# A change to a kernel

A Trainium2 kernel in raw Bass. Each change is traced through the code before it is run; then its result is given, and at the end why.

## The inputs

From the reference program:

~~~python
D_MODEL = 1024
BATCH = 1
SEQ = 256
DEPTH = 1
N_MOD = 6
EPS = 1e-6
GM_CHUNK = 128
GM_HEAD = 128
GM_GROUPS = D_MODEL // GM_HEAD
GM_WIDTH = GM_GROUPS * GM_HEAD
SSM_INNER = 2 * D_MODEL
SSM_HEAD_DIM = 64
SSM_HEADS = SSM_INNER // SSM_HEAD_DIM
SSM_GROUPS = 8
SSM_STATE = 128
SSM_CONV = 4
SSM_CHUNK = 128
CONV_DIM = SSM_INNER + 2 * SSM_GROUPS * SSM_STATE
D_FF = 4 * D_MODEL
IN_SIZES = (GM_WIDTH, GM_WIDTH, SSM_INNER, CONV_DIM, SSM_HEADS, D_MODEL, D_MODEL)
IN_WIDTH = sum(IN_SIZES)
MOBA_HEAD_DIM = 64
MOBA_HEADS = (D_MODEL // 2) // MOBA_HEAD_DIM
MOBA_WIDTH = MOBA_HEADS * MOBA_HEAD_DIM
MOBA_BLOCK = 256
MOBA_TOPK = 3
Q_BLOCK = 128
GLA_HEADS = 4
GLA_VAL_DIM = (D_MODEL // 2) // GLA_HEADS
GLA_KEY_DIM = GLA_VAL_DIM // 2
GLA_VWIDTH = GLA_HEADS * GLA_VAL_DIM
GLA_KWIDTH = GLA_HEADS * GLA_KEY_DIM
GLA_GATE_RANK = 16
GLA_GATE_TAU = 16.0
GLA_CHUNK = 64
MIX_WIDTH = MOBA_WIDTH + GLA_VWIDTH
D_FF_2 = 256 * ((8 * D_MODEL // 3 + 255) // 256)
CONV_WIDTH = 3
def setup_inputs(seed=0):
    out = dict(first_inputs(seed))
    for name, value in second_inputs(seed + 1).items():
        if name != "x":
            out[name + "_2"] = value
    return out
def setup_inputs(seed=0):
    import zlib
    import numpy as np
    out = dict(_drawn_inputs(seed))
    spreads = {}
    factors = {'gm_norm_w': 8.0,
     'gm_bs': 3.605,
     'conv_b': 8.0,
     'd_skip': 5.008,
     'ssm_norm_w': 4.883,
     'attn_norm_g_2': 3.033,
     'b_gate_2': 2.853,
     'gla_norm_g_2': 6.55,
     'ffn_norm_g_2': 3.97,
     'conv_b_2': 4.075,
     'final_norm_g_2': 2.848}
    for name, (base, spread) in spreads.items():
        noise = np.random.default_rng([zlib.crc32(name.encode()), seed]).standard_normal(out[name].shape)
        drawn = base * np.exp(spread * noise) if base else spread * noise
        out[name] = jnp.asarray(drawn.astype(out[name].dtype))
    for name, factor in factors.items():
        out[name] = (out[name] * factor).astype(out[name].dtype)
    return out
~~~

## The kernel

This version passes the check below. Parts that the changes do not touch are left out, as marked.

~~~python
from contextlib import ExitStack, contextmanager
import concourse.bass as bass
from concourse import mybir
ALU = mybir.AluOpType
ACT = mybir.ActivationFunctionType
AX_X = mybir.AxisListType.X
F32 = mybir.dt.float32
F32R = mybir.dt.float32r
U32 = mybir.dt.uint32
P = 128
T = 256
TT = T // P
D = 1024
KT = D // P
EPS = 1e-6
NT = 4
SLOTS = 4
GROUPS_SGU = 8
HEADS = 32
SSD_GROUPS = 8
# ... lines 21 to 23 left out
GLA_HEADS = 4
# ... lines 25 to 34 left out
STAGES = [("v", 2, 1), ("u", 2, 1), ("xbc", 8, 1), ("zg", 8, 1), ("gm", 2, 1), ("ssm", 2, 2), ("out", 2, 1),
          ("ff1", 8, 1), ("ff2", 2, 4), ("in2", 6, 1), ("out2", 2, 1), ("up", 11, 1), ("down", 2, 3)]
GROUP, _g = {}, 0
for _name, _c, _n in STAGES:
    GROUP[_name] = _g
    _g += _c * _n
# ... lines 41 to 47 stand in the diff
FIRST_ORDER = [0, 1, 4, 5, 8, 9, 2, 3, 6, 7, 10, 11]
PE_MOD = 2
N_HALF = 6
# ... lines 51 to 77 left out
def two_blocks(nc, panels, x_t, cols_d, square_d, ws_t, bs_rows, wdt_d, wglr_d, wgu_d, rope_d, levels_d, neg_d, out):
    with ExitStack() as ctx:
        def at(name, kb, shape, dt=F32):
            return nc.alloc_sbuf_tensor_at(name, [P] + shape, dt, offset=16896 + int(kb * 1024))
        def sem(name):
            return ctx.enter_context(nc.semaphore(name))
# ... lines 84 to 87 left out
        xres = at("xres", 48, [KT, T])
        act_hi = at("act_hi", 56, [KT, T], F32R)
        act_lo = at("act_lo", 64, [KT, T], F32R)
# ... lines 91 to 125 left out
        gqk = at("gqk", 84, [4, T])
# ... lines 127 to 130 left out
        scores_t = at("scores_t", 104, [3, GLA_HEADS, P])
        glog = at("glog", 110, [2, T])
        glr_sb = nc.alloc_sbuf_tensor_at("glr_sb", [16, T], F32, offset=16896 + 112 * 1024)
# ... lines 134 to 136 left out
        rope_c = at("rope_c", 127, [2, NT, T])
        rope_s = at("rope_s", 164, [NT, T])
        og_stat = at("og_stat", 200.5, [2, GLA_HEADS * TT])
# ... lines 140 to 148 stand in the diff
        square = at("square", 178.25, [4, P])
        ones = at("ones", 180.25, [P])
        avg_d = at("avg_d", 180.75, [P])
# ... lines 152 to 156 left out
        zero8 = at("zero8", 182.6875, [8])
# ... lines 158 to 166 left out
        wglr = at("wglr", 191.5, [KT, 16])
        wglr_hi = at("wglr_hi", 192.5, [KT, 16], F32R)
        wglr_lo = at("wglr_lo", 193.5, [KT, 16], F32R)
# ... lines 170 to 174 left out
        stat = at("stat", 204.875, [4, TT])
        small = at("small", 204.5, [96])
        exp_a = at("exp_a", 205, [HEADS])
        junk = at("junk", 205.25, [16])
        upto, after, ident, turn = (square[:, i, :] for i in range(4))
        proj_ps = ctx.enter_context(nc.psum_tensor("proj_ps", [P, 2, NT * T], F32))
        aux = ctx.enter_context(nc.psum_tensor("aux", [P, 4, 512], F32))
# ... lines 182 to 186 left out
        used = sem("used")
        evac_act = sem("evac_act")
        evac_dve = sem("evac_dve")
        names = {
            "SP or GpSimd or ACT loads": "cols_in wdt_in early_in sgu_in late_in",
# ... lines 192 to 198 stand in the diff
            "SSD": "stg_ok upto_ok xw_ok cin_ok t_mm cb_mm seg_mm cum_mm st_mm y_mm xdt_ok cbm_ok m_ok y_ok "
                   "btok_ok decay_ok ecum_ok state_ok",
            "gated group norm": "silu_z sig_ok g_ok g2_ok gsq_ok gs_mm gs_ok grt_ok gdiag_ok grow_mm yb_f yb_h yb0_ok yb_ok",
            "mixers' sum": "mix_f mix_h mix_ok",
            "first MLP": "sq_ok ffhi_ok ff_ok",
            "GLA": "glr_mm glr_ok gate_mm gx_abs gx_exp gx_u gx_ln gx_inv lev_d lev_e lev_x lev_mm lev_ok "
# ... lines 205 to 208 left out
            "a register's wait was carried (read by nobody)": "settled",
        }
        S = {n: sem(n) for line in names.values() for n in line.split()}
        def col(name, k=0, n=1):
            return cols[:, COL[name] + k:COL[name] + k + n]
# ... lines 214 to 217 left out
        def _(sp):
# ... lines 219 to 222 left out
            def load_mod(half, rs):
                for r in rs:
                    for a in range(2):
                        dst = mod_first[:, half * KT + 2 * r:half * KT + 2 * r + 2, 512 * a:512 * a + 512]
# ... lines 227 to 234 left out
            def load_mod_pair(rg, first, par, s):
                free(rg, s)
                k, n = 2 * par + s // 2, 512 * (s % 2)
                pair = panels[bass.ds(first * SLOTS + (N_MOD_FIRST + k), 2, step=2 * SLOTS), :, n:n + 512]
# ... lines 239 to 278 left out
        def _(pool):
            step = Steps(pool, S["pool_step"])
# ... lines 281 to 356 left out
        def _(act):
            def split_hi(g, s, rg=None):
                rg = landed_group(g) if rg is None else rg
                act.wait_ge(landed[s], rg * 16 + 16)
                need(act, used, g * SLOTS + (s + 1 - SLOTS))
                nc.scalar.copy(w_hi[:, s, :], raw[:, s, :]).then_inc(hi_done, 1)
            def split_all(g, rg=None):
                for s in range(SLOTS):
                    split_hi(g, s, rg)
            def evac(dst, g, par, func=ACT.Copy):
                act.wait_ge(used, g * SLOTS + SLOTS)
                if not isinstance(g, int):
                    settle(act)
                src = proj_ps[:, par].rearrange("p (n t) -> p n t", n=dst.shape[1])
                if func == ACT.Copy:
                    return nc.scalar.copy(dst, src).then_inc(evac_act, 1)
                return nc.scalar.activation(dst, src, func).then_inc(evac_act, 1)
            def squares(ks, res=None, weight=None):
                for k in ks:
                    if res is None:
                        act.wait_ge(x_in[k // 4], 16)
                    else:
                        act.wait_ge(S["res_ok"], res + k + 1)
# ... lines 380 to 385 stand in the diff
                if src is None:
                    act.wait_ge(S["ms_mm"], n + 1)
                nc.scalar.activation(stat[:, 0], aux[:, 2, 0:TT] if src is None else src, ACT.Sqrt, bias=eps[:]
                                     ).then_inc(S["rt_done"], 1)
            def norm_hi(a, shift, beside, ks=range(KT)):
                for k in ks:
                    act.wait_ge(S["nrm_t"], KT * a + k + 1)
                    nc.scalar.activation(act_hi[:, k], tmp_a[:, k], ACT.Identity, bias=shift(k)).then_inc(S["nrm_hi"], 1)
                    beside(k)
            def ahead(g):
                return lambda k: split_hi(g, SLOTS - 1) if k == 3 else None
            act.wait_ge(S["cols_in"], 16)
            act.wait_ge(S["ready"], N_READY)
            nc.scalar.activation(silu_c[:], col("c", 0, 8), ACT.Silu).then_inc(S["c_ready"], 1)
            nc.scalar.activation(exp_a[:], col("a_log", 0, HEADS), ACT.Exp).then_inc(S["exp_a_ok"], 1)
            act.wait_ge(S["wdt_in"], 16)
            nc.scalar.copy(wdt_hi[:], wdt[:]).then_inc(S["narrow_hi_ok"], 1)
            squares(range(KT))
            act.wait_ge(S["ms_mm"], 1)
            nc.scalar.activation(flat(diag[:]), aux[:, 2, 0:T], ACT.Sqrt, bias=eps[:]).then_inc(S["rt_done"], 1)
# ... lines 406 to 426 left out
            nc.scalar.activation(small[:, 2:4], small[:, 0:2], ACT.Sqrt, bias=eps[:], scale=1.0 / D).then_inc(S["v_rt"], 1)
            split_hi(3, 2)
            split_hi(3, 3)
            act.wait_ge(used, 2 * N_HALF)
            nc.scalar.activation(u_sb[:, 0:4], aux[:, 2:4].rearrange("p a (n t) -> p (a n) t", n=2), ACT.Gelu_apprx_tanh
                                 ).then_inc(evac_act, 1)
            xbc0 = GROUP["xbc"]
            act.wait_ge(S["dt_abs"], 1)
            nc.scalar.activation(dts[:, 5], dts[:, 4], ACT.Exp, scale=-1.0).then_inc(S["dt_exp"], 1)
# ... lines 436 to 438 left out
            split_hi(xbc0, 1)
            act.wait_ge(S["dt_ok"], 1)
            nc.scalar.copy(a_hi[:], dts[:, 1]).then_inc(S["a_hi_ok"], 1)
            act.wait_ge(S["wend_mm"], 1)
            nc.scalar.activation(dts[:, 2, 0], aux[:, 1, 0:HEADS], ACT.Exp).then_inc(S["wend_ok"], 1)
            split_hi(xbc0, 2)
            split_hi(xbc0, 3)
            evac(u_sb[:, 4:8], GROUP["u"] + 1, 1, ACT.Gelu_apprx_tanh)
# ... lines 447 to 455 stand in the diff
            for c in range(8):
                for s in range(SLOTS - 1):
                    split_hi(GROUP["xbc"] + c + 1, s)
                    if c >= 1 and s == 1:
                        conv_silu(c - 1)
                if c == 0:
                    act.wait_ge(S["sgu_y"], 2)
                    nc.scalar.copy(ya_hi[:], u_sb[:]).then_inc(S["sgu_hi"], 1)
                act.wait_ge(used, (GROUP["xbc"] + c) * SLOTS + SLOTS)
# ... lines 465 to 470 left out
            nc.scalar.copy(ones_r[:], ones[:]).then_inc(S["sums_ok"], 1)
# ... lines 472 to 534 left out
            for j in range(2):
# ... lines 536 to 538 left out
                nc.scalar.copy(act_hi[:, 4 * j:4 * j + 4], zg[:, 16 + 4 * j:20 + 4 * j]).then_inc(S["mix_h"], 1)
# ... lines 540 to 548 left out
            def ff1_step(c, par):
                split_all(c + (GROUP["ff1"] + 1), c + (landed_group(GROUP["ff1"]) + 1))
                evac(relu_sb[:, par].rearrange("p (n t) -> p n t", n=NT), c + GROUP["ff1"], par, ACT.Relu)
                act.wait_ge(S["sq_ok"], c + 1)
                settle(act)
                nc.scalar.copy(ff_hi[:, bass.ds(c * NT, NT), :], sq_sb[:, par].rearrange("p (n t) -> p n t", n=NT)
                               ).then_inc(S["ffhi_ok"], 1)
            with act.Fori(0, 4) as i:
                ff1_step(i * 2, 0)
                ff1_step(i * 2 + 1, 1)
# ... lines 559 to 591 stand in the diff
            split_hi(i2 + 2, 1)
            act.wait_ge(S["gx_u"], 1)
            nc.scalar.activation(glog[:], gt[:, 2], ACT.Ln).then_inc(S["gx_ln"], 1)
            act.wait_ge(S["gx_ln"], 1)
            nc.scalar.activation(og2[:, 0:2], glog[:], ACT.Exp, scale=-1.0).then_inc(S["gx_inv"], 1)
            split_hi(i2 + 2, 2)
            split_hi(i2 + 2, 3)
            evac(q_sb[:], i2 + 1, 1)
# ... lines 600 to 609 left out
            def moba_exp(w):
                act.wait_ge(S["max_ok"], w + 1)
                n = 4 if w < 2 else 2
                for h in range(n):
                    part = prob[:, w, h * (512 // n):(h + 1) * (512 // n)]
                    last = nc.scalar.activation(part, part, ACT.Exp, bias=small[:, 32 + 4 * w + h:33 + 4 * w + h], scale=0.125,
# ... lines 616 to 620 left out
            def moba_high(half):
                act.wait_ge(S["ym_mm"], half + 1)
                nc.scalar.copy(flat(mix_hi[:, 4 + 2 * half:6 + 2 * half]), aux[:, 2 + half]).then_inc(S["ym_h"], 1)
            for w in range(2 * SLOTS):
# ... lines 625 to 632 left out
                if w == 1:
                    act.wait_ge(S["og_ms"], 1)
                    nc.scalar.activation(og_stat[:, 0], proj_ps[:, 0, 0:GLA_HEADS * TT], ACT.Sqrt, bias=eps[:]).then_inc(S["og_rt"], 1)
# ... lines 636 to 639 left out
                if w == 2:
                    act.wait_ge(S["gla_f"], 1)
                    nc.scalar.copy(mix_hi[:, 0:4], og[:]).then_inc(S["gla_h"], 1)
# ... lines 643 to 674 stand in the diff
                if j == 1:
                    root_table()
                squares(range(4 * j, 4 * j + 4), RES_DOWN)
            root(4)
        @block.vector
        def _(dve):
            step = Steps(dve, S["dve_step"])
            tt, ts, stt = nc.vector.tensor_tensor, nc.vector.tensor_scalar, nc.vector.scalar_tensor_tensor
            def split_lo(g, s):
                dve.wait_ge(hi_done, g * SLOTS + (s + 1))
                tt(out=w_lo[:, s, :], in0=raw[:, s, :], in1=w_hi[:, s, :].bitcast(F32), op=ALU.subtract).then_inc(taken, 1)
            def split_all(g):
                for s in range(SLOTS):
                    split_lo(g, s)
            def mod_panel(src, k, done, count, first=0):
                c_k = silu_c[:, k:k + 1]
                if k == first:
                    ts(out=mod_acc[:], in0=src, scalar1=c_k, scalar2=0.0, op0=ALU.mult, op1=ALU.add).then_inc(done, 1)
# ... lines 693 to 714 left out
            def inverse(n, dst):
                dve.wait_ge(S["rt_done"], n + 1)
                step(nc.vector.reciprocal(dst, stat[:, 0]))
            def broadcast(n, src, wait=True):
                tt(out=diag[:], in0=spread(ident, 1, TT), in1=spread(src, 2, P), op=ALU.mult).then_inc(S["rs_done"], 1)
                if wait:
                    dve.wait_ge(S["rs_mm"], n)
            rs_ps = aux[:, 3, 0:T]
            def norm_apply(a, scale, shift, beside, ks=range(KT), rs=rs_ps):
                for pair in ks[::2]:
                    for k in (pair, pair + 1):
                        stt(out=tmp_a[:, k], in0=xres[:, k], scalar=scale(k), in1=rs, op0=ALU.mult,
                            op1=ALU.mult).then_inc(S["nrm_t"], 1)
                    for k in (pair, pair + 1):
                        dve.wait_ge(S["nrm_hi"], KT * a + k + 1)
                        dve.wait_ge(S["nrm_t"], KT * a + k + 1)
                        stt(out=act_lo[:, k], in0=tmp_a[:, k], scalar=shift(k), in1=act_hi[:, k].bitcast(F32),
                            op0=ALU.add, op1=ALU.subtract).then_inc(S["nrm_lo"], 1)
# ... lines 733 to 738 stand in the diff
                step(stt(out=small_part, in0=small_part, scalar=-1.0, in1=inverse_u, op0=ALU.mult, op1=ALU.mult))
                step(tt(out=ln, in0=ln, in1=small_part, op=ALU.add))
            def add_residual(par, nts, gate=None, j=None):
                for nt in nts:
                    k = 4 * (par if j is None else j) + nt
                    src = proj_ps[:, par, nt * T:nt * T + T]
                    if gate is None:
                        last = tt(out=xres[:, k], in0=xres[:, k], in1=src, op=ALU.add)
                    else:
                        last = stt(out=xres[:, k], in0=src, scalar=modc[:, gate + k:gate + k + 1], in1=xres[:, k],
                                   op0=ALU.mult, op1=ALU.add)
                    last.then_inc(S["res_ok"], 1)
# ... lines 751 to 756 left out
            nc.vector.memset(zero8[:], 0.0).then_inc(S["ready"], 1)
# ... lines 758 to 822 left out
            tt(out=a_lo[:], in0=dts[:, 1], in1=a_hi[:].bitcast(F32), op=ALU.subtract).then_inc(S["a_parts_ok"], 1)
# ... lines 824 to 826 left out
            dve.wait_ge(evac_act, EVAC_XBC)
            for g in range(GROUPS_SGU):
                if g % 2 == 0:
                    dve.wait_ge(S["sgu_mm"], g // 2 + 1)
                last = stt(out=sgu_t[:, g].rearrange("p (c i) -> p c i", c=TT),
                           in0=aux[:, g // 2, (g % 2) * T:(g % 2) * T + T].rearrange("p (c i) -> p c i", c=TT),
                           scalar=col("gm_norm_w", g), in1=spread(bs_sb[:, g], 1, TT), op0=ALU.mult, op1=ALU.add)
# ... lines 834 to 840 stand in the diff
                    for nt in tiles:
                        out = acc[:, c % 2, nt, back:T]
                        if n == 0 and pair == 0:
                            dve.wait_ge(first_tap, c + 1)
                        elif n == 0:
# ... lines 846 to 852 stand in the diff
                earlier_taps(c, pair, conv_acc, 4, lambda k, j: col("conv_w", 4 * k + j), S["tap_act"], EVAC_XBC,
                             S["tap_dve"], S["conv_done"])
            for c in range(9):
# ... lines 856 to 859 left out
                if c == 0:
                    dve.wait_ge(S["sgu_hi"], 1)
                    dve.wait_ge(S["sgu_y"], 2)
                    tt(out=ya_lo[:], in0=u_sb[:], in1=ya_hi[:].bitcast(F32), op=ALU.subtract).then_inc(S["sgu_done"], 1)
# ... lines 864 to 914 left out
            for q in range(4):
                dve.wait_ge(S["grow_mm"], q + 1)
                for k in range(4 * q, 4 * q + 4):
                    last = stt(out=xbc[:, k], in0=xbc[:, k], scalar=col("ssm_norm_w", k),
# ... lines 919 to 948 left out
            dve.wait_ge(used, (GROUP["out"] + 2) * SLOTS)
            add_residual(1, (2, 3), 16)
            split_lo(GROUP["ff1"], 2)
            dve.wait_ge(S["res_ok"], RES_OUT + KT)
# ... lines 953 to 955 left out
            def ff1_step(c, par):
                split_all(c + (GROUP["ff1"] + 1))
                dve.wait_ge(evac_act, c + (EVAC_FF1 + 1))
                tt(out=sq_sb[:, par], in0=relu_sb[:, par], in1=relu_sb[:, par], op=ALU.mult).then_inc(S["sq_ok"], 1)
                dve.wait_ge(S["ffhi_ok"], c + 1)
                tt(out=ff_lo[:, bass.ds(c * NT, NT), :], in0=sq_sb[:, par].rearrange("p (n t) -> p n t", n=NT),
                   in1=ff_hi[:, bass.ds(c * NT, NT), :].bitcast(F32), op=ALU.subtract).then_inc(S["ff_ok"], 1)
# ... lines 963 to 965 left out
            step(tt(out=small[:, 88:96], in0=col("final_norm_w", 0, KT), in1=col("attn_g", 0, KT), op=ALU.mult))
            for g in range(4):
# ... lines 968 to 982 stand in the diff
            tt(out=stat[:, 3], in0=stat[:, 3], in1=stat[:, 2], op=ALU.mult).then_inc(S["ratio_ok"], 1)
# ... lines 984 to 997 stand in the diff
                step(last)
            dve.wait_ge(S["gate_mm"], 1)
            for t in range(2):
# ... lines 1001 to 1006 stand in the diff
            dve.wait_ge(S["gx_exp"], 1)
            ts(out=gt[:, 2], in0=gt[:, 1], scalar1=1.0, scalar2=None, op0=ALU.add).then_inc(S["gx_u"], 1)
            split_lo(i2 + 2, 1)
# ... lines 1010 to 1013 left out
            step(stt(out=gt[:, 0], in0=og[:, 0:2], scalar=0.0, in1=glog[:], op0=ALU.min, op1=ALU.subtract))
# ... lines 1015 to 1017 left out
            for t in range(2):
                last = nc.vector.tensor_tensor_scan(out=glog[:, t], data0=gt[:, 1, t], data1=gt[:, 0, t], initial=0.0,
# ... lines 1020 to 1028 left out
            def level_pick(l):
# ... lines 1030 to 1037 left out
                for t in range(TT):
                    last = nc.vector.copy_predicated(
# ... lines 1040 to 1089 left out
            for w in range(2 * SLOTS):
                if w == 2:
                    dve.wait_ge(S["og_row"], 1)
                    step(tt(out=og[:], in0=og[:], in1=proj_ps[:, 0].rearrange("p (n t) -> p n t", n=GLA_HEADS), op=ALU.mult))
                    for h in range(GLA_HEADS):
                        last = stt(out=og[:, h], in0=og[:, h], scalar=col("gla_g", h), in1=gr_sb[:, h], op0=ALU.mult, op1=ALU.mult)
                    last.then_inc(S["gla_f"], 1)
                if w == 3:
                    dve.wait_ge(S["gla_f"], 1)
                    dve.wait_ge(S["gla_h"], 1)
                    tt(out=mix_lo[:, 0:4], in0=og[:], in1=mix_hi[:, 0:4].bitcast(F32), op=ALU.subtract).then_inc(S["gla_ok"], 1)
                if w < UNITS:
                    moba_max(w)
                split_lo(i2 + 6 + w // SLOTS, w % SLOTS)
                if w == 1:
                    dve.wait_ge(S["og_rt"], 1)
                    step(nc.vector.reciprocal(og_stat[:, 1], og_stat[:, 0]))
                    tt(out=og2[:].rearrange("p h (t i) -> p (h t) i", t=TT), in0=spread(ident, 1, GLA_HEADS * TT),
                       in1=spread(og_stat[:, 1], 2, P), op=ALU.mult).then_inc(S["og_diag"], 1)
                if w < UNITS:
                    moba_normalise(w)
# ... lines 1111 to 1129 stand in the diff
            def glu_low(c):
                dve.wait_ge(S["glu_h"], c + 1)
                part = slice(2 * c, 2 * c + 2)
                tt(out=glu_lo[:, part, :], in0=glu_sb[:, c % 2], in1=glu_hi[:, part, :].bitcast(F32),
# ... lines 1134 to 1149 stand in the diff
            add_residual(1, range(NT), j=0)
            for g in range(3, 5):
                split_all(GROUP["down"] + g + 1)
            dve.wait_ge(S["bank_done"], 4)
            add_residual(0, (0, 1), j=1)
            dve.wait_ge(used, (GROUP["down"] + 6) * SLOTS)
            add_residual(0, (2, 3), j=1)
            dve.wait_ge(S["res_ok"], RES_DOWN + KT)
            inverse(5, stat[:, 1])
            broadcast(5, stat[:, 1])
            for k in range(KT):
                last = stt(out=tmp_a[:, k], in0=xres[:, k], scalar=col("final_g", k), in1=rs_ps, op0=ALU.mult, op1=ALU.mult)
                if k % 2:
                    last.then_inc(S["fin_ok"], 1)
        @block.tensor
        def _(pe):
            mm = nc.tensor.matmul
            def panel(g, s, par, x_hi, x_lo, k0=0, first=False, last=False, rg=None, ks=2, release=1, acc=None, nts=range(NT)):
                rg = landed_group(g) if rg is None else rg
                pe.wait_ge(taken, rg * SLOTS + (s + 1))
                for nt in nts:
                    dst = (proj_ps[:, par] if acc is None else acc)[:, nt * T:nt * T + T]
                    for k in range(ks):
                        hi = w_hi[:, s, k * 512 + nt * P:k * 512 + nt * P + P]
                        lo = w_lo[:, s, k * 512 + nt * P:k * 512 + nt * P + P]
                        xh, xl = x_hi[:, k0 + k], x_lo[:, k0 + k]
                        mm(dst, hi, xh, start=first and k == 0 and nt % 2 == 0, stop=False, skip_group_check=True)
                        mm(dst, hi, xl, start=False, stop=False, skip_group_check=True)
                        ins = mm(dst, lo, xh, start=False, stop=last and k == ks - 1, skip_group_check=True)
                if release:
                    ins.then_inc(used, release)
                return ins
# ... lines 1182 to 1189 left out
            def keep_clock(n):
                for _ in range(n):
                    mm(aux[:, 0], ones[:], flat(square[:]), start=True, stop=True)
            def chunk(g, par, rg=None, x_ready=None):
                for s in range(SLOTS):
                    if x_ready:
                        pe.wait_ge(x_ready[0], x_ready[1] + 2 * s + 2)
                    panel(g, s, par, act_hi, act_lo, 2 * s, s == 0, s == SLOTS - 1, rg)
            def token_panel(g, s, par, k0, first=False, last=False):
                pe.wait_ge(taken, landed_group(g) * SLOTS + (s + 1))
                for t in range(TT):
                    dst = proj_ps[:, par, t * 512:t * 512 + 512]
# ... lines 1202 to 1208 left out
            def mean_square(n, ks, weighted=False):
                for k in ks:
                    for w, (sq, done, summed) in enumerate(((tmp_b, "sq_done", "sq_sum"), (tmp_a, "sqw_done", "sqw_sum"))[:1 + weighted]):
                        if k == 0:
                            pe.wait_ge(S[summed], 1 if w else n)
                        else:
                            pe.wait_ge(S[done], (0 if w else KT * n) + k + 1)
                        for t in range(TT):
                            ins = mm(aux[:, 2, w * TT + t:w * TT + t + 1], sq[:, k, t * P:t * P + P], avg_d[:, 0:1],
                                     start=k + w + t == 0, stop=k == KT - 1, skip_group_check=True)
                if KT - 1 in ks:
                    ins.then_inc(S["ms_mm"], 1)
            def row_of(n):
                pe.wait_ge(S["rs_done"], n)
                mm(aux[:, 3, 0:T], ones[:], flat(diag[:]), start=True, stop=True).then_inc(S["rs_mm"], 1)
# ... lines 1224 to 1250 left out
            def dt_part(ks):
                for k in ks:
                    for t in range(TT):
                        dst = aux[:, 0, t * HEADS:t * HEADS + HEADS]
# ... lines 1255 to 1303 left out
            def group_sum(g):
                last = isinstance(g, int) and g == SSD_GROUPS - 1
# ... lines 1306 to 1315 left out
            def ssd(g, par, mod, first=False, last=False):
                x_hi, x_lo = (ya_hi, ya_lo) if last else (act_hi, act_lo)
# ... lines 1318 to 1406 left out
            pe.wait_ge(S["res_ok"], RES_OUT + KT)
            with pe.Fori(0, 4) as i:
                for par in range(2):
                    c = i * 2 + par
                    pe.wait_ge(evac_act, c + (EVAC_FF1 - 1))
                    chunk(c + GROUP["ff1"], par, c + landed_group(GROUP["ff1"]), (S["nrm_lo"], KT))
            for j in range(2):
                pe.wait_ge(evac_act, EVAC_FF1 + 7 + j)
                for g in range(4 - j):
                    for s in range(SLOTS):
                        pe.wait_ge(S["ff_ok"], (8 * g + 2 * s) // 4 + 1)
                        panel(GROUP["ff2"] + 4 * j + g, s, j, ff_hi, ff_lo, 8 * g + 2 * s, g == 0 and s == 0, g == 3 and s == 3)
                        if (j, g, s) == (1, 1, 0):
# ... lines 1420 to 1442 stand in the diff
            for t in range(2):
# ... lines 1444 to 1450 stand in the diff
                else:
                    pe.wait_ge(S["lev_x"], l)
                if l >= 2:
                    pe.wait_ge(S["lev_ok"], l - 1)
                bank = 2 * (l % 2)
                for t in range(1 if l == 8 else TT):
                    for h in range(GLA_HEADS):
                        rows, pair = slice(64 * (h % 2), 64 * (h % 2) + 64), h // 2
                        if l == 0:
                            keys, queries = (gqk[rows, a + pair, t * P:t * P + P] for a in (2, 0))
                        elif l == 8:
                            keys, queries = (gx[rows, (l - 1) % 2, pair * T + a * P:pair * T + a * P + P] for a in (0, 1))
                        else:
                            keys = queries = gx[rows, (l - 1) % 2, pair * T + t * P:pair * T + t * P + P]
                        at_col = (2 * t + pair) * P
# ... lines 1466 to 1472 stand in the diff
            pe.wait_ge(evac_act, EVAC_IN2 + 3)
            for s in range(SLOTS):
                token_panel(i2 + 4, s, 0, 2 * s, s == 0, s == SLOTS - 1)
# ... lines 1476 to 1521 left out
            for w in range(2 * SLOTS):
# ... lines 1523 to 1536 left out
                if w == 0:
                    pe.wait_ge(evac_act, EVAC_IN2 + 5)
                    pe.wait_ge(S["lev_ok"], 9)
                    for h in range(GLA_HEADS):
                        dst = proj_ps[:, 0, h * T:h * T + T]
# ... lines 1542 to 1555 left out
                for v in ((), (), (), (), (0, 1), (2, 3), (4,), (5,))[w]:
                    moba_values(v)
            for n in range(4, 6):
# ... lines 1559 to 1574 stand in the diff
                    c = i * 2 + (4 - par)
                    pe.wait_ge(S["fc_done"], c * NT - NT)
                    chunk(c + GROUP["up"], par, c + landed_group(GROUP["up"]))
            for j in range(2):
                par = (j + 1) % 2
                pe.wait_ge(S["fc_done"], (10 + j) * NT)
# ... lines 1581 to 1595 left out
def kernel(**inputs):
# ... lines 1597 to 1625 left out
    def taps(m):
# ... lines 1627 to 1632 left out
        "ffn_g": tiles(w["ffn_norm_g_2"][0]), "fconv_w": taps(glu_order(w["conv_w_2"][0])),
        "fconv_b": tiles(glu_order(w["conv_b_2"][0])), "final_g": tiles(w["final_norm_g_2"]),
# ... lines 1635 to 1667 left out
~~~

## The check

Each version is built for the chip and then run in the instruction-level simulator with its race detector on. The run must end, and the outputs must be finite and agree with the reference within bounds. A version can fail by a data race, a semaphore race, a deadlock, NaN or inf, wrong values, a read of memory that it has not written, or a refusal by the build. The simulator fills memory that was never written with NaN and refuses most reads of bytes that still belong to an earlier tile.

## Change 1, to the kernel above

~~~diff
--- before.py
+++ after.py
@@ -41,7 +41,7 @@
 MOD_PAIRS_FIRST = 2
 N_MOD_FIRST = MOD_PAIRS_FIRST * KT
 N_RAW = _g + 8
-EVAC_XBC, EVAC_ZG, EVAC_FF1, EVAC_IN2, EVAC_UP = 4, 12, 20, 28, 34
+EVAC_XBC, EVAC_ZG, EVAC_FF1, EVAC_IN2, EVAC_UP = 4, 12, 20, 27, 33
 RES_OUT, RES_FF2, RES_OUT2, RES_DOWN = 0, 8, 16, 24
 N_READY = 7
 UNITS = 6
@@ -140,9 +140,15 @@
         mix_hi = at("mix_hi", 136, [KT, T], F32R)
         mix_lo = at("mix_lo", 144, [KT, T], F32R)
         prob = at("prob", 152, [6, 512])
+        rr_sb = at("rr_sb", 152, [T])
+        pre2_hi = at("pre2_hi", 136, [KT, T], F32R)
+        pre2_lo = at("pre2_lo", 144, [KT, T], F32R)
         prob_t = at("prob_t", 164, [6, 512])
         glu_hi = at("glu_hi", 72, [GLU_TILES, T], F32R)
         glu_lo = at("glu_lo", 94, [GLU_TILES, T], F32R)
+        pre3_hi = at("pre3_hi", 94, [KT, T], F32R)
+        pre3_lo = at("pre3_lo", 102, [KT, T], F32R)
+        up0 = at("up0", 110, [NT, T])
         fconv_acc = at("fconv_acc", 125, [2, NT, T])
         glu_sb = at("glu_sb", 133, [2, 2, T])
         cols = at("cols", 176, [NCOLS])
@@ -192,7 +198,7 @@
             "an engine's own steps": "dve_step pool_step",
             "memsets and first conversions": "ready c_ready narrow_hi_ok narrow_ok ws_masked exp_a_ok",
             "modulation": "mod_acc_ok mod_mm mod_done",
-            "RMS norms": "sq_done ms_mm rt_done rs_done nrm_t nrm_hi nrm_lo sqw_done sq_sum sqw_sum rs_mm ratio_ok res_ok bank_done",
+            "RMS norms": "sq_done ms_mm rt_done rs_done nrm_t nrm_hi nrm_lo sqw_done sq_sum sqw_sum rs_mm ratio_ok res_ok bank_done pre_hi pre_lo rr_ok",
             "SGU": "v_ss v_rt v_ready sgu_mm sgu_y sgu_hi sgu_done",
             "dt": "dt_mm dt_abs dt_exp dt_u dt_ln dt_ok a_hi_ok a_parts_ok sums_ok wend_mm wend_ok",
             "convolution": "tap_act tap_dve conv_done xbc_done",
@@ -380,6 +386,13 @@
                     nc.scalar.activation(tmp_b[:, k], xres[:, k], ACT.Square).then_inc(S["sq_done"], 1)
                     if weight:
                         nc.scalar.activation(tmp_a[:, k], xres[:, k], ACT.Square, scale=weight(k)).then_inc(S["sqw_done"], 1)
+            def unscaled_hi(ks, dst, res, scale):
+                for k in ks:
+                    act.wait_ge(S["res_ok"], res + k + 1)
+                    nc.scalar.activation(dst[:, k], xres[:, k], ACT.Identity, bias=zero8[:, 0:1], scale=scale(k)).then_inc(S["pre_hi"], 1)
+            def row_scale(n):
+                act.wait_ge(S["rs_mm"], n)
+                nc.scalar.copy(rr_sb[:], aux[:, 3, 0:T]).then_inc(S["rr_ok"], 1)
             def root_table():
                 nc.scalar.activation(junk[:, 15:16], eps[:], ACT.Sqrt)
             def root(n, src=None):
@@ -447,9 +460,10 @@
             def conv_silu(c):
                 act.wait_ge(S["conv_done"], NT * (c + 1))
                 nc.scalar.activation(xbc[:, NT * c:NT * c + NT], conv_acc[:, c % 2], ACT.Silu).then_inc(S["xbc_done"], 1)
-            def last_tap(c, acc, w, b, done):
+            def last_tap(c, acc, w, b, done, src=None):
                 for nt in range(NT):
-                    ins = nc.scalar.activation(acc[:, c % 2, nt], proj_ps[:, c % 2, nt * T:nt * T + T], ACT.Identity,
+                    tile_nt = proj_ps[:, c % 2, nt * T:nt * T + T] if src is None else src[:, nt]
+                    ins = nc.scalar.activation(acc[:, c % 2, nt], tile_nt, ACT.Identity,
                                                bias=b(NT * c + nt), scale=w(NT * c + nt))
                     if nt % 2:
                         ins.then_inc(evac_act if nt == NT - 1 else done, 1)
@@ -559,33 +573,33 @@
             final_w = lambda k: col("final_norm_w", k)
             for g in range(4):
                 split_all(GROUP["ff2"] + g + 1)
+            scale2 = lambda k: small[:, 88 + k:89 + k]
+            act.wait_ge(S["late_in"], 80)
+            nc.scalar.copy(wglr_hi[:], wglr[:]).then_inc(S["narrow_hi_ok"], 1)
+            unscaled_hi(range(4), pre2_hi, RES_FF2, scale2)
             squares(range(4), RES_FF2, final_w)
             for g in range(4, 7):
                 split_all(GROUP["ff2"] + g + 1)
             root_table()
+            unscaled_hi((4, 5), pre2_hi, RES_FF2, scale2)
             squares((4, 5), RES_FF2, final_w)
+            i2 = GROUP["in2"]
             for s in range(SLOTS - 1):
-                split_hi(GROUP["in2"], s)
+                split_hi(i2, s)
             squares((6, 7), RES_FF2, final_w)
+            unscaled_hi((6, 7), pre2_hi, RES_FF2, scale2)
+            split_hi(i2, 3)
             root(2)
             act.wait_ge(S["ratio_ok"], 1)
             root(3, stat[:, 3])
-            norm_hi(2, lambda k: zero8[:, k:k + 1], ahead(GROUP["in2"]))
-            act.wait_ge(S["late_in"], 80)
-            nc.scalar.copy(wglr_hi[:], wglr[:]).then_inc(S["narrow_hi_ok"], 1)
-            i2 = GROUP["in2"]
+            row_scale(2)
+            norm_hi(2, lambda k: zero8[:, k:k + 1], lambda k: split_hi(i2 + 1, k // 2) if k % 2 else None)
             def level_exp(e):
                 m = (LEVELS + [P])[e]
                 view = gd[:, e % 2].rearrange("p (n m) -> p n m", m=2 * m)
                 act.wait_ge(S["lev_d"], e + 1)
                 nc.scalar.activation(view[:, :, m:2 * m], view[:, :, m:2 * m], ACT.Exp)
                 nc.scalar.activation(view[:, :, 0:m], view[:, :, 0:m], ACT.Exp, scale=-1.0).then_inc(S["lev_e"], 1)
-            split_all(i2 + 1)
-            act.wait_ge(used, i2 * SLOTS + SLOTS)
-            nc.scalar.activation(gqk[:, 0:2], proj_ps[:, 0, 0:2 * T].rearrange("p (n t) -> p n t", n=2), ACT.Copy, scale=0.125)
-            nc.scalar.copy(gqk[:, 2:4], proj_ps[:, 0, 2 * T:].rearrange("p (n t) -> p n t", n=2)).then_inc(evac_act, 1)
-            act.wait_ge(S["glr_mm"], 1)
-            nc.scalar.copy(glr_sb[:], aux[0:16, 0, 0:T]).then_inc(S["glr_ok"], 1)
             split_hi(i2 + 2, 0)
             act.wait_ge(S["gx_abs"], 1)
             nc.scalar.activation(gt[:, 1], gt[:, 0], ACT.Exp, scale=-1.0).then_inc(S["gx_exp"], 1)
@@ -643,32 +657,41 @@
                 if w == 6:
                     moba_high(0)
             moba_high(1)
+            up, scale3 = GROUP["up"], lambda k: col("ffn_g", k)
+            split_hi(up, 0)
+            unscaled_hi((0, 1), pre3_hi, RES_OUT2, scale3)
+            split_hi(up, 1)
+            unscaled_hi((2, 3), pre3_hi, RES_OUT2, scale3)
             squares(range(4), RES_OUT2)
-            for s in range(2):
-                split_hi(GROUP["up"], s)
             root_table()
             squares((4, 5), RES_OUT2)
-            split_hi(GROUP["up"], 2)
+            unscaled_hi((4, 5), pre3_hi, RES_OUT2, scale3)
             squares((6, 7), RES_OUT2)
+            split_hi(up, 2)
+            unscaled_hi((6, 7), pre3_hi, RES_OUT2, scale3)
+            split_hi(up, 3)
             root(3)
-            norm_hi(3, lambda k: zero8[:, k:k + 1], ahead(GROUP["up"]))
+            row_scale(4)
+            norm_hi(3, lambda k: zero8[:, k:k + 1], lambda k: split_hi(up + 1, k // 2) if k % 2 else None)
             def gate_silu(c):
                 act.wait_ge(S["fc_done"], NT * (c + 1))
                 nc.scalar.activation(fconv_acc[:, c % 2, 0:2], fconv_acc[:, c % 2, 0:2], ACT.Silu).then_inc(S["fc_silu"], 1)
             def glu_high(c):
                 act.wait_ge(S["glu_f"], c + 1)
                 nc.scalar.copy(glu_hi[:, 2 * c:2 * c + 2], glu_sb[:, c % 2]).then_inc(S["glu_h"], 1)
-            for c in range(12):
+            fconv_w, fconv_b = (lambda k: col("fconv_w", 3 * k + 2)), (lambda k: col("fconv_b", k))
+            act.wait_ge(evac_dve, 6)
+            last_tap(0, fconv_acc, fconv_w, fconv_b, S["ftap_act"], up0)
+            for c in range(1, 12):
                 for s in range(SLOTS - 1):
-                    split_hi(GROUP["up"] + c + 1, s)
-                    if c >= 1 and s == 1:
+                    split_hi(up + c + 1, s)
+                    if s == 1:
                         gate_silu(c - 1)
-                if c >= 1:
-                    glu_high(c - 1)
+                glu_high(c - 1)
                 if c < 11:
-                    act.wait_ge(used, (GROUP["up"] + c) * SLOTS + SLOTS)
-                    last_tap(c, fconv_acc, lambda k: col("fconv_w", 3 * k + 2), lambda k: col("fconv_b", k), S["ftap_act"])
-                split_hi(GROUP["up"] + c + 1, SLOTS - 1)
+                    act.wait_ge(used, (up + c) * SLOTS + SLOTS)
+                    last_tap(c, fconv_acc, fconv_w, fconv_b, S["ftap_act"])
+                split_hi(up + c + 1, SLOTS - 1)
             for j in range(2):
                 for g in range(1 - j, 3 - j):
                     split_all(GROUP["down"] + 3 * j + g + 1)
@@ -733,6 +756,11 @@
                         beside(k)
             def ahead(g):
                 return lambda k: split_lo(g, SLOTS - 1) if k == KT - 1 else None
+            def unscaled_lo(ks, hi, lo, scale, count):
+                for n, k in enumerate(ks):
+                    dve.wait_ge(S["pre_hi"], count + k + 1)
+                    stt(out=lo[:, k], in0=xres[:, k], scalar=scale(k), in1=hi[:, k].bitcast(F32), op0=ALU.mult,
+                        op1=ALU.subtract).then_inc(S["pre_lo"], 1)
             def softplus_lost(e, u, small_part):
                 step(stt(out=small_part, in0=u, scalar=1.0, in1=e, op0=ALU.subtract, op1=ALU.subtract))
             def softplus_add(inverse_u, ln, small_part):
@@ -834,7 +862,7 @@
             last.then_inc(S["sgu_y"], 1)
             dve.wait_ge(S["sgu_y"], 1)
             tt(out=u_sb[:], in0=u_sb[:], in1=sgu_t[:], op=ALU.mult).then_inc(S["sgu_y"], 1)
-            def earlier_taps(c, pair, acc, taps, w, first_tap, last_evac, tap_sem, done):
+            def earlier_taps(c, pair, acc, taps, w, first_tap, last_evac, tap_sem, done, src=None):
                 tiles = (2 * pair, 2 * pair + 1)
                 behind = (c * NT + 2 * pair) * (taps - 2)
                 for n, back in enumerate(range(1, taps)):
@@ -846,7 +874,8 @@
                             dve.wait_ge(evac_act, last_evac + c + 1)
                         else:
                             dve.wait_ge(tap_sem, behind + 2 * (n - 1) + nt % 2 + 1)
-                        ins = stt(out=out, in0=proj_ps[:, c % 2, nt * T:nt * T + T - back], scalar=w(NT * c + nt, taps - 1 - back),
+                        behind_nt = proj_ps[:, c % 2, nt * T:nt * T + T - back] if src is None else src[:, nt, 0:T - back]
+                        ins = stt(out=out, in0=behind_nt, scalar=w(NT * c + nt, taps - 1 - back),
                                   in1=out, op0=ALU.mult, op1=ALU.add)
                         ins.then_inc(done if back == taps - 1 else tap_sem, 1)
             def conv_taps(c, pair):
@@ -968,15 +997,24 @@
                 split_all(GROUP["ff2"] + g + 1)
             dve.wait_ge(used, (GROUP["ff2"] + 4) * SLOTS)
             add_residual(0, range(NT), 40)
+            def lo2(ks):
+                unscaled_lo(ks, pre2_hi, pre2_lo, lambda k: small[:, 88 + k:89 + k], 0)
+            lo2(range(4))
+            dve.wait_ge(S["narrow_hi_ok"], 2)
+            tt(out=wglr_lo[:], in0=wglr[:], in1=wglr_hi[:].bitcast(F32), op=ALU.subtract).then_inc(S["narrow_ok"], 1)
             for g in range(4, 7):
                 split_all(GROUP["ff2"] + g + 1)
+            i2 = GROUP["in2"]
             dve.wait_ge(S["bank_done"], 2)
             add_residual(1, (0, 1), 40)
-            split_lo(GROUP["in2"], 0)
-            split_lo(GROUP["in2"], 1)
+            split_lo(i2, 0)
+            lo2((4, 5))
+            split_lo(i2, 1)
             dve.wait_ge(used, (GROUP["ff2"] + 8) * SLOTS)
             add_residual(1, (2, 3), 40)
-            split_lo(GROUP["in2"], 2)
+            split_lo(i2, 2)
+            lo2((6, 7))
+            split_lo(i2, 3)
             dve.wait_ge(S["res_ok"], RES_FF2 + KT)
             inverse(2, stat[:, 2])
             step(tt(out=stat[:, 3], in0=stat[:, 2], in1=aux[:, 2, TT:2 * TT], op=ALU.mult))
@@ -984,14 +1022,16 @@
             inverse(3, stat[:, 1])
             step(tt(out=stat[:, 1], in0=stat[:, 1], in1=stat[:, 2], op=ALU.mult))
             broadcast(2, stat[:, 1])
-            norm_apply(2, lambda k: small[:, 88 + k:89 + k], lambda k: zero8[:, k:k + 1], ahead(GROUP["in2"]))
-            dve.wait_ge(S["narrow_hi_ok"], 2)
-            tt(out=wglr_lo[:], in0=wglr[:], in1=wglr_hi[:].bitcast(F32), op=ALU.subtract).then_inc(S["narrow_ok"], 1)
-            step(nc.vector.memset(scores_t[:], 0.0))
-            i2 = GROUP["in2"]
-            split_all(i2 + 1)
-            dve.wait_ge(S["nrm_t"], 3 * KT)
-            broadcast(3, stat[:, 2], wait=False)
+            def glr_scaled():
+                dve.wait_ge(S["glr_mm"], 1)
+                dve.wait_ge(S["rr_ok"], 1)
+                tt(out=glr_sb[:], in0=aux[0:16, 0, 0:T], in1=rr_sb[0:16, :], op=ALU.mult).then_inc(S["glr_ok"], 1)
+            def beside_norm2(k):
+                if k == 5:
+                    glr_scaled()
+                elif k % 2:
+                    split_lo(i2 + 1, {1: 0, 3: 1, 7: 2}[k])
+            norm_apply(2, lambda k: small[:, 88 + k:89 + k], lambda k: zero8[:, k:k + 1], beside_norm2)
             def first_output(ks):
                 for k in ks:
                     last = stt(out=xres[:, k], in0=xres[:, k], scalar=col("final_norm_w", k), in1=rs_ps, op0=ALU.mult, op1=ALU.mult)
@@ -1001,6 +1041,15 @@
                 last = ts(out=og[:, t], in0=aux[:, 1, t * T:t * T + T], scalar1=col("b_gate", t), scalar2=None, op0=ALU.add)
             step(last)
             stt(out=gt[:, 0], in0=og[:, 0:2], scalar=-1.0, in1=og[:, 0:2], op0=ALU.mult, op1=ALU.max).then_inc(S["gx_abs"], 1)
+            dve.wait_ge(used, (i2 + 1) * SLOTS)
+            for nt in range(NT):
+                last = stt(out=gqk[:, nt], in0=proj_ps[:, 0, nt * T:nt * T + T], scalar=0.125 if nt < 2 else 1.0, in1=rr_sb[:],
+                           op0=ALU.mult, op1=ALU.mult)
+            last.then_inc(evac_dve, 1)
+            split_lo(i2 + 1, 3)
+            dve.wait_ge(S["nrm_t"], 3 * KT)
+            broadcast(3, stat[:, 2], wait=False)
+            step(nc.vector.memset(scores_t[:], 0.0))
             split_lo(i2 + 2, 0)
             dve.wait_ge(S["rs_mm"], 3)
             first_output(range(4))
@@ -1111,19 +1160,33 @@
                 if w == 6:
                     moba_low(0)
             moba_low(1)
+            up = GROUP["up"]
+            def lo3(ks):
+                unscaled_lo(ks, pre3_hi, pre3_lo, lambda k: col("ffn_g", k), KT)
             dve.wait_ge(used, GROUP["out2"] * SLOTS + 6)
             add_residual(0, range(NT))
-            split_lo(GROUP["up"], 0)
-            split_lo(GROUP["up"], 1)
+            split_lo(up, 0)
+            lo3((0, 1))
+            split_lo(up, 1)
             dve.wait_ge(S["bank_done"], 3)
             add_residual(1, (0, 1))
+            lo3((2, 3))
             dve.wait_ge(used, GROUP["out2"] * SLOTS + 8)
             add_residual(1, (2, 3))
-            split_lo(GROUP["up"], 2)
+            lo3((4, 5))
+            split_lo(up, 2)
+            lo3((6, 7))
+            split_lo(up, 3)
             dve.wait_ge(S["res_ok"], RES_OUT2 + KT)
             inverse(4, stat[:, 1])
             broadcast(4, stat[:, 1])
-            norm_apply(3, lambda k: col("ffn_g", k), lambda k: zero8[:, k:k + 1], ahead(GROUP["up"]))
+            norm_apply(3, lambda k: col("ffn_g", k), lambda k: zero8[:, k:k + 1],
+                       lambda k: split_lo(up + 1, k // 2) if k % 2 else None)
+            dve.wait_ge(S["rr_ok"], 2)
+            dve.wait_ge(used, (up + 1) * SLOTS)
+            for nt in range(NT):
+                last = tt(out=up0[:, nt], in0=proj_ps[:, 0, nt * T:nt * T + T], in1=rr_sb[:], op=ALU.mult)
+            last.then_inc(evac_dve, 1)
             def glu_product(c):
                 dve.wait_ge(S["fc_silu"], c + 1)
                 tt(out=glu_sb[:, c % 2], in0=fconv_acc[:, c % 2, 0:2], in1=fconv_acc[:, c % 2, 2:4], op=ALU.mult).then_inc(S["glu_f"], 1)
@@ -1134,16 +1197,17 @@
                    op=ALU.subtract).then_inc(S["glu_ok"], 1)
             def fconv_taps(c, pair):
                 earlier_taps(c, pair, fconv_acc, 3, lambda k, j: col("fconv_w", 3 * k + j), S["ftap_act"], EVAC_UP,
-                             S["ftap_dve"], S["fc_done"])
-            for c in range(12):
+                             S["ftap_dve"], S["fc_done"], None if c else up0)
+            dve.wait_ge(evac_dve, 6)
+            for c in range(1, 12):
                 for s in range(SLOTS):
-                    if c and s < 2:
+                    if s < 2:
                         fconv_taps(c - 1, s)
-                    elif c and s == 2:
+                    elif s == 2:
                         glu_product(c - 1)
-                    elif c:
+                    else:
                         glu_low(c - 1)
-                    split_lo(GROUP["up"] + c + 1, s)
+                    split_lo(up + c + 1, s)
             for g in range(1, 3):
                 split_all(GROUP["down"] + g + 1)
             dve.wait_ge(used, (GROUP["down"] + 3) * SLOTS)
@@ -1420,23 +1484,26 @@
                             mean_square(2, (0,), True)
             by_banks(GROUP["ff2"] + 7, range(SLOTS), 1, ff_hi, ff_lo, lambda s: 24 + 2 * s,
                      between=lambda: mean_square(2, (4, 5), True))
-            keep_clock(1)
-            mean_square(2, (6, 7), True)
-            keep_clock(1)
-            row_of(2)
-            keep_clock(2)
+            def first_chunk(g, x_hi, x_lo, count, means, row):
+                for s in range(SLOTS):
+                    pe.wait_ge(S["pre_lo"], count + 2 * s + 2)
+                    panel(g, s, 0, x_hi, x_lo, 2 * s, s == 0, s == SLOTS - 1)
+                    if s == 0:
+                        means()
+                    if s == 1:
+                        row()
             i2 = GROUP["in2"]
-            pe.wait_ge(S["res_ok"], RES_FF2 + KT)
-            ready2 = (S["nrm_lo"], 2 * KT)
-            chunk(i2, 0, x_ready=ready2)
+            pe.wait_ge(S["res_ok"], RES_FF2 + KT // 2)
+            first_chunk(i2, pre2_hi, pre2_lo, 0, lambda: mean_square(2, (6, 7), True), lambda: row_of(2))
             pe.wait_ge(S["narrow_ok"], 2)
             for k in range(KT):
                 dst = aux[0:16, 0, 0:T]
-                mm(dst, wglr_hi[:, k], act_hi[:, k], start=k == 0, stop=False)
-                mm(dst, wglr_hi[:, k], act_lo[:, k], start=False, stop=False)
-                ins = mm(dst, wglr_lo[:, k], act_hi[:, k], start=False, stop=k == KT - 1)
+                mm(dst, wglr_hi[:, k], pre2_hi[:, k], start=k == 0, stop=False)
+                mm(dst, wglr_hi[:, k], pre2_lo[:, k], start=False, stop=False)
+                ins = mm(dst, wglr_lo[:, k], pre2_hi[:, k], start=False, stop=k == KT - 1)
             ins.then_inc(S["glr_mm"], 1)
-            row_of(3)
+            pe.wait_ge(S["res_ok"], RES_FF2 + KT)
+            pe.wait_ge(S["nrm_lo"], 2 * KT + 2)
             panel(i2 + 1, 0, 1, act_hi, act_lo, 0, True)
             pe.wait_ge(S["glr_ok"], 1)
             pe.wait_ge(S["late_in"], 80)
@@ -1444,7 +1511,10 @@
                 ins = mm(aux[:, 1, t * T:t * T + T], wgu[:, t * P:t * P + P], glr_sb[:], start=True, stop=True)
             ins.then_inc(S["gate_mm"], 1)
             for s in range(1, SLOTS):
+                pe.wait_ge(S["nrm_lo"], 2 * KT + 2 * s + 2)
                 panel(i2 + 1, s, 1, act_hi, act_lo, 2 * s, False, s == 3)
+                if s == 1:
+                    row_of(3)
             def level_mm(l):
                 if l == 0:
                     pe.wait_ge(S["gx_abs"], 1)
@@ -1466,7 +1536,10 @@
                         ins = mm(aux[:, bank + h % 2, at_col:at_col + P], keys, queries, start=True, stop=True)
                 ins.then_inc(S["lev_mm"], 1)
             for c in range(2):
-                pe.wait_ge(evac_act, EVAC_IN2 + 1 + c)
+                if c == 0:
+                    pe.wait_ge(evac_dve, 5)
+                else:
+                    pe.wait_ge(evac_act, EVAC_IN2 + 2)
                 for s in range(SLOTS):
                     panel(i2 + 2 + c, s, c, act_hi, act_lo, 2 * s, s == 0, s == 3)
                     level_mm(4 * c + s)
@@ -1559,16 +1632,12 @@
                 pe.wait_ge(S["ym_ok"], n % 2 + 1)
                 out2_panel(n)
             by_banks(o2 + 1, (2, 3), 1, mix_hi, mix_lo, lambda s: 2 * s, between=lambda: None)
-            mean_square(3, (0, 4, 5))
-            keep_clock(1)
-            mean_square(3, (6, 7))
-            keep_clock(1)
-            row_of(4)
-            keep_clock(2)
+            pe.wait_ge(S["res_ok"], RES_OUT2 + KT // 2)
+            first_chunk(GROUP["up"], pre3_hi, pre3_lo, KT, lambda: mean_square(3, (0, 4, 5, 6, 7)), lambda: row_of(4))
             pe.wait_ge(S["res_ok"], RES_OUT2 + KT)
-            for c in range(3):
+            for c in range(1, 3):
                 if c == 2:
-                    pe.wait_ge(S["fc_done"], NT)
+                    pe.wait_ge(evac_dve, 6)
                 chunk(GROUP["up"] + c, c % 2, x_ready=(S["nrm_lo"], 3 * KT))
             with pe.Fori(0, 4) as i:
                 for par in (1, 0):
~~~

### Trace

1. Hunks in diff order.
 - Constants: `EVAC_IN2` 28 to 27, `EVAC_UP` 34 to 33.
 - Buffers: `rr_sb` at 152, `pre2_hi/lo` at 136/144, `pre3_hi/lo` at 94/102, `up0` at 110.
 - Semaphores `pre_hi`, `pre_lo`, `rr_ok`.
 - ACT: `unscaled_hi`, and `row_scale` reading `aux[:, 3, 0:T]`; `last_tap` gains `src`; the order around norms 2 and 3 changes; the `gqk` and `glr_sb` copies leave ACT.
 - DVE: `unscaled_lo`, `glr_scaled`, the `gqk` scaling, `up0`, `earlier_taps` with `src`; broadcast(3) and the `scores_t` memset move.
 - PE: `first_chunk` replaces the mean/row/chunk sequence twice; `row_of(3)` moves; two waits change to `evac_dve`.

2. Evacuation counts. FF1 ends with `evac_act` at 20+8 = 28. Formerly groups i2 and i2+1 made it 29 and 30. Now only `evac(q_sb[:], i2 + 1, 1)` remains, giving 29, and `EVAC_IN2 + 2` is 29. Later waits with `EVAC_IN2 + 3` mean 30, one less than before, which is right. For up, 33 precede it; `last_tap(0)` gives 34 = `EVAC_UP + 1`. For c=5 the value is 39, and for c=10 it is 44. The `evac_dve` values 5 and 6 assume four earlier increments; those lines are left out.

3. Does the second norm deadlock? ACT does `unscaled_hi((4, 5))` after `res_ok` 14, produced by `add_residual(1, (0, 1), 40)` before DVE's `split_lo(i2, 0)`. ACT then splits i2 slots 0 to 2, squares 6 and 7, makes `pre_hi` 7 and 8, and splits slot 3. DVE's `lo2((6, 7))` waits for `pre_hi` 7 and 8. PE's slot 0 waits for `pre_lo` 2, runs the means, then slot 1 waits for 4 and `row_of(2)` waits for `rs_done` 2. ACT's `root(2)` needs only the means, its `root(3)` needs `ratio_ok`, and DVE's broadcast needs both roots. Slots 2 and 3 come after and wait for 6 and 8. No circle.

4. Does `glr_scaled` at k=5 block PE? PE's `glr_mm` follows all four i2 panels and needs `narrow_ok` 2, which DVE signalled before this norm. PE then waits `nrm_lo` 2*8+2 = 18, reached at k=1, and afterwards `glr_ok`. ACT's `split_hi(i2 + 1, k // 2)` at k=7 needs i2 slot 3 used, already true. `row_of(3)` waits for `rs_done` 3. DVE reaches broadcast(3) after `gate_mm`, which PE issues earlier. Closed.

5. `act.wait_ge(S["late_in"], 80)` now precedes the ff2 squares. Whether those loads stand behind a later release is in lines left out.

6. Third norm: `lo3` waits for `pre_hi` 8+k+1: 9 for k=0, 13 for k=4, 16 for k=7. PE waits for `pre_lo` 10, 12, 14, 16. ACT's `split_hi(up, 1)` needs `used` up*4-2, available before the last two out2 panels. `first_chunk` starts at `res_ok` 16+4, when bank pair 0 has been read. Chunk 1 waits for `res_ok` 24; chunk 2 waits for `evac_dve` 6, after the reads of `proj_ps[:, 0]`. The Fori starts at c=3 with `fc_done` 8, next c=4 with 12, and ends at c=10 with 36. Counts agree.

7. Storage. `pre3` fills 94 to 110 and `up0` 110 to 114. `glu_lo` covers 94 to 116, but `glu_low(0)` follows DVE's wait for all of up chunk 0. Tiles 16 to 19 fall on `up0` and are written at c=8 and 9, long after both readers of `up0` finish. `rr_sb` shares 152 with `prob`; the second `row_scale` follows all MOBA work. The previous occupants of 136 to 152 in the first MLP are left out. The f32r writes keep the same dtype as the existing pairs.

8. Operand rules: `gqk` and `up0` each take one PSUM tensor and the SBUF `rr_sb`. That satisfies the one-PSUM-input rule of the Trainium skill's PSUM page. `rr_sb[0:16]` and `aux[0:16]` start at partition 0.

9. Who else touches aux bank 3 when `row_scale(2)` runs? ACT has `act.wait_ge(S["rs_mm"], n)` and then `nc.scalar.copy(rr_sb[:], aux[:, 3, 0:T])`. DVE's `broadcast` ends in `dve.wait_ge(S["rs_mm"], n)` with the same n=2, and `norm_apply` at once issues `stt(out=tmp_a[:, k], ..., in1=rs)` for k=0 and 1, with `rs_ps = aux[:, 3, 0:T]`. One PE increment frees both engines, on all four quadrants of the same bank.

10. Does another line separate them? DVE's first wait after these two instructions is `nrm_hi` 17, and ACT produces it after `row_scale`. This holds back k=2 onward but not k=0 and 1. `rr_ok` is awaited only at k=5. ACT's `norm_hi` wait on `nrm_t` stands after the copy. Thus the first pair is unordered against the copy. The same pattern recurs with `row_scale(4)` and `norm_apply(3)`, where `rr_ok` 2 is awaited after the whole norm.

11. Is read against read harmless? The Trainium skill's PSUM page says that a ScalarE read beside a VectorE read of one bank and quadrant raises `PSUM_COLLISION`, and that readers mostly get wrong data. The kernel's convolution shows the opposite arrangement: `last_tap` signals after each pair of tiles, one bank, and DVE reads a bank only after ACT has left it. Here nothing does that.

12. Reuse of bank 3 by `row_of(3)`: DVE passed `rr_ok` 1 before broadcast(3), so ACT's read is ordered ahead of that write. Only the concurrent reads remain.

13. The counts, slot releases and overlaps that can be followed close. The open place is aux bank 3, met first in norm 2 and again in norm 3, with both engines released together. It carries the risk that the detector counts only conflicts with a write, in which case the version would run through. The forecast is a PSUM bank conflict between ACT's `row_scale(2)` and DVE's first `norm_apply` reads.

Verdict before the run: it fails with a data race (chance of passing: 48 in 100).

### Result

The version failed with a data race.

~~~text
PsumBankConflict: PSUM bank conflict (core 0): Activation READ(aux) and the earlier DVE READ(aux) both use PSUM bank 7, partitions 0-31, and nothing orders them: the earlier instruction is DVE instruction #539 and engine Activation is only synchronized with DVE instructions through #537.
Prior Instruction I-3357 : DVE TensorScalarPtr out=[dt.float32@tmp_a_82_set+256:[[2048, 128], [1, 256]]] in=[dt.float32@xres_53_set+256:[[2048, 128], [1, 256]], dt.float32@small_147_set+89:[[96, 128], [1, 1]], dt.float32@aux_set+1536:[[2048, 128], [1, 256]]] op0=AluOpType.mult reverse0=False op1=AluOpType.mult reverse1=False apply_transpose=False is_tensor_scalar_addr=False is_scalar_tensor_tensor=True is_tensor_tensor_scan=False negate_second_output=False  update:S[nrm_t]++1
Current Instruction I-1673 : ACT TensorCopy wait:S[rs_mm]>=2 out=[dt.float32@rr_sb_108_set:[[256, 128], [1, 256]]] in=[dt.float32@aux_set+1536:[[2048, 128], [1, 256]]]  update:S[rr_ok]++1
~~~

## Trying a fix

Steps 9 to 11 found it: the message's PSUM bank 7 is `aux` bank 3, I-1673 is `row_scale(2)` behind `rs_mm` 2, and I-3357, DVE #539, is `norm_apply`'s k=1 read. DVE must await `rr_ok` before both norms, the third having the same slip.

~~~diff
--- before.py
+++ after.py
@@ -1023,4 +1023,5 @@
             step(tt(out=stat[:, 1], in0=stat[:, 1], in1=stat[:, 2], op=ALU.mult))
             broadcast(2, stat[:, 1])
+            dve.wait_ge(S["rr_ok"], 1)
             def glr_scaled():
                 dve.wait_ge(S["glr_mm"], 1)
@@ -1181,4 +1182,5 @@
             inverse(4, stat[:, 1])
             broadcast(4, stat[:, 1])
+            dve.wait_ge(S["rr_ok"], 2)
             norm_apply(3, lambda k: col("ffn_g", k), lambda k: zero8[:, k:k + 1],
                        lambda k: split_lo(up + 1, k // 2) if k % 2 else None)
~~~

`rr_ok` rises when ACT's copy completes, so every DVE read of `aux` bank 3 then follows it. No circle arises: after `rs_mm`, `row_scale` waits for nothing from DVE, and the counts 1 and 2 match its two calls. The run had already reached norm 2, so the earlier `late_in` wait is passable. The main risk is a later fault so far hidden, such as reuse of 94 to 114 or 152 against left-out users. Chance of passing: 77 in 100.

The patched version passed the check.

The run passes with both waits. The norm 3 hunk was not tested alone, so no run shows it needed, but the printed code leaves the same two reads unordered there; nothing was run on a chip. The patch cures the fault and gives up the overlap of ACT's copy with DVE's first two products. "DVE must await `rr_ok`" is too strong: a copy ordered after DVE's first two reads would also do, since DVE's later reads in the norm follow its wait for `nrm_hi`, which ACT raises after the copy. A copy ordered after all eight reads would not fit norm 2 as written, because `glr_scaled` awaits `rr_ok` at k=5. The older waits, in `glr_scaled` and after norm 3, are now redundant. No further place shows.

## Why change 1 failed

The Trainium skill's PSUM page gives the rule: two engines may not use one bank and quadrant at the same time, and two reads count. Before the change DVE alone read this row during the norm, since ACT had no `row_scale`.

The result on a chip could be wrong where the two reads overlap in time: the page records `PSUM_COLLISION` and mostly wrong data for such readers.

The trace in hindsight. The forecast before the first run was right, although the chance of 48 in 100 left it nearly even. Steps 9 and 10 decided it. The message confirms that the checker counts read against read, which settles the doubt in step 13. The repeat at norm 3 was not reached by the failing run; the patched version orders it too. Steps 2, 5 and 7 left doubts on omitted lines: four earlier `evac_dve` increments, the `late_in` loads and the old occupants of 136 to 152. The patched version keeps all three and passes in the simulator, which settles them for that check alone.

To carry over. When a change gives a second engine a read of a PSUM bank that another engine already reads, check that a wait puts one engine's read after the other's. An increment that releases both engines orders neither against the other. Two reads of one bank and quadrant need an order between the engines just as a write would.
